# A change to a kernel

A Trainium2 kernel in Tile. Each change is traced through the code before it is run; then its result is given, and at the end why.

## The inputs

From the reference program:

~~~python
D_MODEL = 1024
BATCH = 1
SEQ = 256
DEPTH = 2
CHUNK = 64
N_MEM = 256
ROPE_THETA = 10000.0
LN_EPS = 1e-5
POOL_GROUPS = 4
POOL_GROUP_DIM = 128
POOL_WINDOWS = (2, 4, 8, 16)
POOL_WIDTH = POOL_GROUPS * POOL_GROUP_DIM
ATT_HEADS = 8
ATT_HEAD_DIM = 64
ATT_WIDTH = ATT_HEADS * ATT_HEAD_DIM
IDX_HEADS = 8
IDX_HEAD_DIM = 64
TOPK_MAX = 256
Q_BLOCK = 128
MEM_HEADS = 4
MEM_HEAD_DIM = 128
MEM_WIDTH = MEM_HEADS * MEM_HEAD_DIM
N_BRANCH = 3
BRANCH_WIDTH = 512
IN_WIDTHS = (POOL_WIDTH, ATT_WIDTH, ATT_WIDTH, ATT_WIDTH, IDX_HEADS * IDX_HEAD_DIM,
             IDX_HEAD_DIM, IDX_HEADS, MEM_WIDTH, N_BRANCH * D_MODEL)
D_IN = sum(IN_WIDTHS)
N_EXPERTS = 16
N_GROUPS = 4
EXPERTS_PER_GROUP = N_EXPERTS // N_GROUPS
TOP_K_EXPERTS = 2
GROUP_SCORE_TOPK = 2
D_EXPERT = 512
MOE_BLOCK = 128
DN_ALPHA = (2 * DEPTH) ** 0.25
DN_BETA = (8 * DEPTH) ** -0.25
HEAD_DIM = 64
MIX_WIDTH = D_MODEL
N_HEADS_TOTAL = MIX_WIDTH // HEAD_DIM
SWA_HEADS = N_HEADS_TOTAL // 2
WINDOW = 128
def setup_inputs(seed=0):
    out = dict(first_inputs(seed))
    for name, value in second_inputs(seed + 1).items():
        if name != "x":
            out[name + "_2"] = value
    return out
def setup_inputs(seed=0):
    import zlib
    import numpy as np
    out = dict(_drawn_inputs(seed))
    spreads = {}
    factors = {'b_in': 2.811,
     'pool_scale': 5.107,
     'norm1_2': 3.345,
     'swa_q_norm_2': 8.0,
     'swa_k_norm_2': 8.0,
     'swa_sinks_2': 8.0,
     'fox_q_norm_2': 8.0,
     'fox_k_norm_2': 8.0,
     'mlstm_i_bias_2': 64.0,
     'mlstm_out_norm_2': 7.484}
    for name, (base, spread) in spreads.items():
        noise = np.random.default_rng([zlib.crc32(name.encode()), seed]).standard_normal(out[name].shape)
        drawn = base * np.exp(spread * noise) if base else spread * noise
        out[name] = __import__('jax').numpy.asarray(drawn.astype(out[name].dtype))
    for name, factor in factors.items():
        out[name] = (out[name] * factor).astype(out[name].dtype)
    return out
~~~

## The kernel

This version passes the check below. Parts that the changes do not touch are left out, as marked.

~~~python
import math
from contextlib import ExitStack
import concourse.bass as bass
import concourse.tile as tile
from concourse import mybir
F32 = mybir.dt.float32
F32R = mybir.dt.float32r
BF16 = mybir.dt.bfloat16
I32 = mybir.dt.int32
AF = mybir.ActivationFunctionType
OP = mybir.AluOpType
AX = mybir.AxisListType
EN = mybir.EngineType
PSUM = bass.MemoryType.PSUM
P = 128
S = 256
D = 1024
NB = 2
DEPTH = 2
ALPHA = (2 * DEPTH) ** 0.25
NEG = -1.0e30
CAP = 64
NE = 16
RAW_BUFS = 6
T4 = 6
# ... lines 26 to 35 stand in the diff
    def rows(self, g, n):
        return self.parts[g // 4][:, g % 4:g % 4 + n]
class Kernel:
    def __init__(self, nc, tc, ctx, I, C, out, dbg=None):
        self.nc, self.tc, self.ctx = nc, tc, ctx
        self.I, self.C, self.out = I, C, out
        self.dbg = dbg or {}
        self.cp = ctx.enter_context(tc.tile_pool(name="const", bufs=1))
        self.first_pool = tc.tile_pool(name="const1", bufs=1, side="right")
        self.cp1 = self.first_pool.__enter__()
        self.xp = ctx.enter_context(tc.tile_pool(name="xp", bufs=1))
        self.rawp = ctx.enter_context(tc.tile_pool(name="raw", bufs=RAW_BUFS))
        self.branch_pool = tc.tile_pool(name="branch", bufs=1, reuse_waits="tile")
        self.RB = self.branch_pool.__enter__()
        self.pp = ctx.enter_context(tc.tile_pool(name="pp", bufs=4, space=PSUM))
        self.n = 0
        self.t(self.RB, [P, 8, S], F32, "gate", 1)
        self.consts()
    def nm(self, s):
        self.n += 1
        return f"{s}_{self.n}"
    def t(self, pool, shape, dt, tag, bufs=None):
        return pool.tile(shape, dt, name=self.nm(tag), tag=tag, bufs=bufs)
    def psd(self):
        return self.t(self.pp, [P, 512], F32, "d")
    def psa(self):
        return self.t(self.pp, [P, 512], F32, "a")
    def dump(self, name, ap):
        if name in self.dbg:
            self.nc.sync.dma_start(self.dbg[name], ap)
    def load(self, src, k, pool=None, tag="raw", bufs=None):
        f = src.shape[1]
        parts = []
        for k0 in range(0, k, 4):
            kk = min(4, k - k0)
            r = self.t(pool or self.rawp, [P, kk * f], F32, tag, bufs)
            v = r.rearrange("p (k f) -> p k f", k=kk)
            self.nc.sync.dma_start(v, src[k0 * P:(k0 + kk) * P].rearrange("(k p) f -> p k f", p=P))
            parts.append(v)
        return Chunk(parts, k, f)
    def split(self, src, shape, gain=None):
        nc = self.nc
        hi = self.t(self.wp, shape, F32R, "wh", 3)
        lo = self.t(self.wp, shape, F32R, "wl", 3)
        if gain is None:
            nc.scalar.copy(hi, src)
            nc.vector.tensor_tensor(lo, src, hi, OP.subtract)
        else:
            for k in range(shape[1]):
                g = gain[:, k:k + 1]
                nc.scalar.activation(hi[:, k], src[:, k], AF.Copy, scale=g)
                nc.vector.scalar_tensor_tensor(lo[:, k], src[:, k], g, hi[:, k], OP.mult, OP.subtract)
        return hi, lo
    def mm3(self, ps, sh, sl, mh, ml, start, stop):
        mm = self.nc.tensor.matmul
        mm(ps, sh, mh, start=start, stop=False)
        mm(ps, sh, ml, start=False, stop=False)
        mm(ps, sl, mh, start=False, stop=stop)
    def dense_tok(self, xT, raws, ks=None, pss=None, start=True, stop=True, early=False, late=False, G=2,
                  gain=None):
        xh, xl = xT
        ks = ks or range(0, raws[0].k, G)
        pss = pss or [[self.psd()[:, :r.f] for _ in range(NB)] for r in raws]
        steps = [(g, h) for g in ks for h in range(len(raws))]
        seen = [[not start] * NB for _ in raws]
        left = [[len(ks) * G] * NB for _ in raws]
        def go(g, h, w, b):
            hi, lo = w
            for k in range(g, g + G):
                c = slice(b * P, b * P + P)
                left[h][b] -= 1
                self.mm3(pss[h][b], xh[:, k, c], xl[:, k, c], hi[:, k - g], lo[:, k - g],
                         not seen[h][b], stop and left[h][b] == 0)
                seen[h][b] = True
        while steps:
            n = TAIL if late or early and len(steps) <= TAIL else 1
            late = False
            part = [(g, h, self.split(raws[h].rows(g, G), [P, G, raws[h].f],
                                      None if gain is None else gain[:, g:g + G]))
                    for g, h in steps[:n]]
            steps = steps[n:]
            for b in range(NB):
# ... lines 118 to 123 stand in the diff
        m = f // width
        banks = [(bank or self.psd)() for _ in range((m + 1) // 2)]
        outs = [banks[j // 2][:width, (j % 2) * S:(j % 2) * S + S] for j in range(m)]
        for g in range(0, K, G):
            hi, lo = self.split(raw.rows(g, G), [P, G, f], None if gain is None else gain[:, g:g + G])
            for k in range(g, g + G):
                for j in range(m):
                    c = slice(j * width, (j + 1) * width)
                    self.mm3(outs[j], hi[:, k - g, c], lo[:, k - g, c], xh[:, k], xl[:, k],
                             k == 0 and j % 2 == 0, k == K - 1 and (j % 2 == 1 or j == m - 1))
        return banks, outs
    def transposed(self, x, pool, tag="big", bufs=4):
# ... lines 136 to 138 left out
        for b in range(NB):
            for q in range(2):
                ps = self.psa().rearrange("p (k c) -> p k c", k=4)
                for k in range(4):
                    kk = 4 * q + k
                    nc.tensor.transpose(ps[:, k], x[b][:, kk * P:(kk + 1) * P], self.ident)
                h = hi[:, 4 * q:4 * q + 4, b * P:b * P + P]
                nc.scalar.copy(h, ps)
# ... lines 147 to 156 left out
    def consts(self):
        nc = self.nc
        self.ident = self.cp.tile([P, P], F32, name="ident")
        nc.scalar.dma_start(self.ident, self.C["ident"])
        self.half = self.cp.tile([P, 1], F32, name="half")
        nc.gpsimd.memset(self.half, -0.5)
    def more_consts(self):
# ... lines 164 to 171 left out
        nc.gpsimd.tensor_scalar(self.alpha, self.ident, ALPHA, None, OP.mult)
# ... lines 173 to 238 left out
    def mem_rows(self, w=None):
        nc = self.nc
        mem = self.t(self.RB, [P, NB, D], F32, "br", 3)
# ... lines 242 to 251 left out
    def mem_T(self, mem):
        return self.transposed([mem[:, b] for b in range(NB)], self.RB, "br", 3)
    def mem_kv(self, l, mT, A, wv=None):
        nc = self.nc
        w = self.I["w_mem_kv"][l]
        pss, = self.dense_tok(mT, [wv or self.load(w[:, 512:1024], 8)],
                              pss=[[self.psa() for _ in range(NB)]], late=True)
# ... lines 259 to 263 left out
        for i, bk in enumerate(banks):
            nc.scalar.copy(mkT[:, 2 * i:2 * i + 2], bk.rearrange("p (j c) -> p j c", j=2))
        return mkT, mv
    def proj_tok(self, xT, l, c0, M, tag, bufs):
        bias = self.bcast(M, self.I["b_in"][l, c0:c0 + 512], 512, "bias", 1)
        o = self.t(M, [P, NB, 512], F32, tag, bufs)
        pss, = self.dense_tok(xT, [self.load(self.I["w_in"][l][:, c0:c0 + 512], 8)])
        for b in range(NB):
            self.nc.vector.tensor_tensor(o[:, b], pss[b], bias, OP.add)
        return o
    def indexer(self, iqT, ikT, iw, M):
# ... lines 275 to 278 left out
        for b in range(NB):
# ... lines 280 to 282 left out
            for i0 in range(0, 4, per):
                ps = [self.psa().rearrange("p (h n) -> p h n", h=per) for _ in range(2)]
                for i in range(per):
                    for e in range(2):
                        r = slice(64 * e, 64 * e + 64)
# ... lines 288 to 297 left out
            self.dump(f"score{b}", acc)
            for _ in range(8):
# ... lines 300 to 304 left out
            masks.append(mask)
        return masks
    def pair_scores(self, qT, cols, n, j, m, key):
        sc = [self.psa()[:, 0:m * n].rearrange("p (h n) -> p h n", h=m) for _ in range(2)]
        for hh in range(m):
            for e in range(2):
                r = slice(64 * e, 64 * e + 64)
                self.nc.tensor.matmul(sc[e][:, hh], qT[r, j + hh, cols], key(j + hh, r),
                                      start=True, stop=True)
        return sc
    def weighted(self, po, pr, b, pool, value):
        nc = self.nc
        pt = self.psa().rearrange("p (e k c) -> p e k c", e=2, k=2)[:, :, :b + 1]
        for e in range(2):
            for k in range(b + 1):
# ... lines 320 to 325 stand in the diff
                                 start=(k == 0), stop=(k == b))
    def dsa(self, qT, kT, v, masks, M, A):
        nc = self.nc
        hi, lo = self.branch()
        for b in range(NB):
            n = P * (b + 1)
            cols = slice(b * P, b * P + P)
            po = self.psa().rearrange("p (j c) -> p j c", j=4)
            for j in (0, 2):
                sc = self.pair_scores(qT, cols, n, j, 2, lambda j, r: kT[r, j, :n])
                for hh in range(2):
                    pr = []
                    for e in range(2):
# ... lines 339 to 342 left out
                        pr.append(self.softmax_rows(s, mx, n, A, 0.125))
                    self.weighted(po[:, j + hh], pr, b, A,
                                  lambda e, k: v[:, k, (2 * (j + hh) + e) * 64:][:, :64])
            self.split_out(po, hi[:, :, cols], lo[:, :, cols])
# ... lines 347 to 350 left out
    def mem_att(self, mqT, mkT, mv, M, A):
# ... lines 352 to 354 left out
        for b in range(NB):
            cols = slice(b * P, b * P + P)
            po = self.psa().rearrange("p (j c) -> p j c", j=4)
            for j in range(0, 4, 2):
                sc = self.psa().rearrange("p (h n) -> p h n", h=2)
                for hh in range(2):
                    nc.tensor.matmul(sc[:, hh], mqT[:, j + hh, cols], mkT[:, j + hh],
# ... lines 362 to 364 left out
                pr = [self.softmax_rows(sc[:, hh], mx[:, hh:hh + 1], S, A, scale) for hh in range(2)]
                pt = self.psa().rearrange("p (h k c) -> p h k c", h=2, k=2)
                for hh in range(2):
                    for k in range(2):
                        nc.tensor.transpose(pt[:, hh, k], pr[hh][:, k * P:k * P + P], self.ident)
                pT = self.t(A, [P, 2, 2, P], F32, "pT", 2)
                nc.scalar.copy(pT, pt)
                for hh in range(2):
                    h = j + hh
                    for k in range(2):
                        nc.tensor.matmul(po[:, h], mv[:, k, h * P:h * P + P], pT[:, hh, k],
                                         start=(k == 0), stop=(k == 1))
            self.split_out(po, hi[:, :, cols], lo[:, :, cols])
        return hi, lo
    def pool_branch(self, u, l, M, A):
# ... lines 380 to 382 left out
        rows = self.t(A, [4, P], F32, "psr", 1)
# ... lines 384 to 404 left out
    def gates(self, xT, l, n, gb, M):
        g = self.t(self.RB, [P, 8, S], F32, "gate", 1)
        for h in range(2):
            c0 = 3144 + n * D + h * 512
            _, outs = self.dense_T(xT, self.load(self.I["w_in"][l][:, c0:c0 + 512], 8))
# ... lines 410 to 414 left out
    def merge(self, acc, g, br, l, n, first, M):
        nc = self.nc
        for h in range(2):
            w = self.load(self.I["w_br"][l, n][:, h * 512:h * 512 + 512], 4)
            banks, _ = self.dense_T(br, w)
# ... lines 420 to 429 left out
    def ln_stats(self, st, b):
# ... lines 431 to 434 left out
        mv, rs = self.mv[:, b], self.rs[:, b:b + 1]
# ... lines 436 to 458 left out
    def first_mix(self, l, x, mem):
        nc, tc, I = self.nc, self.tc, self.I
        M, A = self.M, self.A
        mkT, mv = mem
        rows = self.t(M, [28, P], F32, "brow", 1)
        nc.scalar.dma_start(rows, I["b_in"][l, 2632:6216].rearrange("(j p) -> j p", p=P))
        xT = self.transposed([x[:, b] for b in range(NB)], M)
# ... lines 466 to 478 left out
        _, (o72,) = self.dense_T(xT, wik, 72, 4)
        ikw_T = self.t(A, [72, S], F32, "dT", 1)
        nc.scalar.copy(ikw_T, o72)
        ps = self.psa().rearrange("p (b c) -> p b c", b=2)
# ... lines 483 to 493 left out
        ps = self.psa()
# ... lines 495 to 508 left out
        qT = roped(512)
        kT = roped(1024)
# ... lines 511 to 553 left out
        def columns(h, b):
            ps = self.psa().rearrange("p (k c) -> p k c", k=4)
            for k in range(4):
                nc.tensor.transpose(ps[:, k], x[:, b, (4 * h + k) * P:(4 * h + k + 1) * P], self.ident)
            nc.scalar.copy(xr[:, 4 * h:4 * h + 4, b * P:b * P + P], ps)
# ... lines 559 to 567 left out
        def add(h, b):
            nc.gpsimd.tensor_tensor(halves(h, b), halves(h, b), bb[:, h * 512:h * 512 + 512], OP.add)
        pss, = self.dense_tok((mh, ml), [ws[0]])
# ... lines 571 to 574 left out
        pss, = self.dense_tok((mh, ml), [ws[1]], early=True)
# ... lines 576 to 635 left out
        rows = self.A.tile([32, P], F32, name="lnrows")
        for i, n in enumerate(("ln1_g", "ln1_b")):
            nc.sync.dma_start(rows[16 * i:16 * i + 16], self.I[n].rearrange("l (k p) -> (l k) p", p=P))
        ps = self.psa()
        nc.tensor.transpose(ps[:, 0:32], rows, self.ident[:32, :32])
        cols = self.A.tile([P, 2, DEPTH, 8], F32, name="lncols")
        nc.vector.tensor_copy(cols, ps[:, 0:32].rearrange("p (i l k) -> p i l k", i=2, l=DEPTH))
        ps = self.psa()
# ... lines 644 to 650 left out
        ps = self.psa()[:, 0:4 * NE].rearrange("p (i l e) -> p i l e", i=2, l=DEPTH)
# ... lines 652 to 671 left out
        xT = self.t(E, [P, 8, P], F32, tag, 2)
# ... lines 673 to 692 left out
        pr = self.t(E, [P, NB * 4, 6], F32, "rpr", 1)
# ... lines 694 to 720 left out
        rk = self.t(E, sh, F32, "rrk", 1)
# ... lines 722 to 724 left out
    def gate_weights(self, sc, sel, pk, E):
# ... lines 726 to 732 left out
        G = self.t(E, sh, F32, "rG", 1)
# ... lines 734 to 739 left out
    def overflow(self, l, x, acc, rk, G, E):
        nc, I = self.nc, self.I
# ... lines 742 to 745 left out
        for b in range(NB):
            xT = self.token_columns(x, b, E, "y")
            for e in range(NE):
                gate = self.psa()[:, 0:P]
                mm(gate, Go[:, b, e:e + 1].to_broadcast([P, P]), self.ident, start=True, stop=True)
                hT = self.t(E, [P, 4, P], F32, "y", 2)
# ... lines 752 to 770 left out
    def moe(self, l, x, pre):
        nc, tc, I = self.nc, self.tc, self.I
# ... lines 773 to 775 left out
        with tc.tile_pool(name=f"moe{l}", bufs=1, reuse_waits="tile") as E:
# ... lines 777 to 782 left out
            sc, sel, rk, pk = self.route(logits, E, aside)
# ... lines 784 to 799 left out
            def back(p, s):
                ps = self.psa()
                pT = ps[:, 0:S].rearrange("p (b c) -> p b c", b=NB)
                for b in range(NB):
                    nc.tensor.transpose(pT[:, b], s[:, b], self.ident)
                for b in range(NB):
                    mm(ps[:, S:S + 2], s[:, b], G[:, b, 2 * p:2 * p + 2], start=(b == 0), stop=(b == 1))
                sT = self.t(E, [P, NB, P], F32R, "selT", 1)
                nc.scalar.copy(sT, pT)
# ... lines 809 to 812 left out
            def hidden(w, g_):
                hs = []
                for i in range(2):
# ... lines 816 to 820 left out
                    hs.append(ps)
# ... lines 822 to 825 left out
            def turned(sl):
                ps = self.psa()
                for k in range(4):
                    nc.tensor.transpose(ps[:, k * P:k * P + P], sl[:, k * P:k * P + P], self.ident)
                nc.scalar.copy(sl, ps)
                return sl.rearrange("p (k c) -> p k c", k=4)
            def result(p, w, hT, sT, gsl):
                ys = []
                for h in range(2):
                    ps = self.psa()
                    for k in range(4):
                        for a in range(2):
                            mm(ps[64 * a:64 * a + 64], hT[:, k, 64 * a:64 * a + 64],
# ... lines 839 to 842 left out
                    ys.append(y)
# ... lines 844 to 849 left out
            mT = None
# ... lines 851 to 854 left out
            G, most = self.gate_weights(sc, sel, pk, E)
            nxt = [self.expert_weights(l, 1, n) for n in ("w1", "w3")]
            if not NOFALL:
                n = nc.values_load(most[0:1, 0:1], min_val=0, max_val=S)
# ... lines 859 to 872 stand in the diff
                if p < 7:
                    s = slots(p + 1)
                    g_ = gather(s)
                result(p, w[2], hT, sT, gsl)
        self.R3_.__exit__(None, None, None)
        self.R2_.__exit__(None, None, None)
        return acc, (g, bb), mT
    def last_norm(self, r, g, b, out):
        nc = self.nc
        st = [self.t(self.cp, [P, 2, 6], F32, "bst", 2) for _ in range(NB)]
# ... lines 883 to 902 left out
    def gain_columns(self):
        nc = self.nc
        rows = self.t(self.cp, [32, P], F32, "grows", 1)
        for i, n in enumerate(("norm1_2", "norm2_2")):
            nc.gpsimd.dma_start(rows[16 * i:16 * i + 16], self.I[n].rearrange("l (k p) -> (l k) p", p=P))
        ps = self.psa()
        nc.tensor.transpose(ps[:, 0:32], rows, self.ident[:32, :32])
        cols = self.t(self.cp, [P, 2, DEPTH, 8], F32, "gcols", 1)
        nc.vector.tensor_copy(cols, ps[:, 0:32].rearrange("p (i l k) -> p i l k", i=2, l=DEPTH))
        self.gains = cols
    def layer_params(self, l):
        nc, I, N = self.nc, self.I, self.C2
        gq = self.bcast(N, I["swa_q_norm_2"][l], 64, "gq", 1, nc.scalar)
        gk = self.bcast(N, I["swa_k_norm_2"][l], 64, "gk", 1, nc.scalar)
        fg = self.t(N, [P, 2, 64], F32, "fg", 1)
        nc.scalar.dma_start(fg[:, 0], I["fox_q_norm_2"][l].partition_broadcast(P))
        nc.scalar.dma_start(fg[:, 1], I["fox_k_norm_2"][l].partition_broadcast(P))
        nc.gpsimd.tensor_scalar(fg[:, 0], fg[:, 0], 0.125, None, OP.mult)
        sinks = self.bcast(N, I["swa_sinks_2"][l], 8, "sinks", 1, nc.scalar)
        fb = self.t(N, [P, 8], F32, "fbias", 1)
        nc.scalar.dma_start(fb[:, 0:4], I["fox_f_bias_2"][l].partition_broadcast(P))
        nc.scalar.dma_start(fb[:, 4:8], I["mlstm_f_bias_2"][l].partition_broadcast(P))
        ibias = self.bcast(N, I["mlstm_i_bias_2"][l], 4, "ibias", 1, nc.scalar)
        og = self.bcast(N, I["mlstm_out_norm_2"][l].rearrange("h d -> (h d)"), 256, "og", 1, nc.scalar)
        nc.gpsimd.tensor_scalar(og, og, 0.5, None, OP.mult)
        tabs = {}
        for name, g in (("q", gq), ("k", gk)):
# ... lines 930 to 932 left out
            nc.gpsimd.tensor_tensor(c, self.cos2, g[:, None, :].to_broadcast([P, NB, 64]), OP.mult)
            nc.gpsimd.tensor_tensor(s_[:, :, 0:32], self.sin2[:, :, 0:32],
                                    g[:, None, 32:64].to_broadcast(sh), OP.mult)
            nc.gpsimd.tensor_tensor(s_[:, :, 32:64], self.sin2[:, :, 32:64],
                                    g[:, None, 0:32].to_broadcast(sh), OP.mult)
            tabs[name] = (c, s_)
        return tabs, fg, sinks, fb, ibias, og
    def mean_squares(self, x, pool):
        nc = self.nc
        ms = []
        for b in range(NB):
# ... lines 944 to 947 left out
            ms.append(ss)
        return ms
    def head_rstd(self, z, heads, N, tag, eps=1e-6):
        nc = self.nc
        sq = self.t(N, [P, 640], F32, "junk", 1)[:, :heads * 64]
        nc.scalar.activation(sq, z, AF.Square)
        v = self.t(N, [P, heads], F32, tag + "v", 2)
        nc.vector.tensor_reduce(v, sq.rearrange("p (h d) -> p h d", d=64), AX.X, OP.add)
        nc.vector.tensor_scalar(v, v, 1.0 / 64, eps, OP.mult, OP.add)
        y = self.t(N, [P, heads], F32, tag + "y", 2)
        nc.gpsimd.tensor_tensor(y, v, self.half.to_broadcast([P, heads]), OP.pow)
        return y
# ... lines 960 to 976 left out
    def second_layer(self, l, x, last):
        nc, tc, I = self.nc, self.tc, self.I
        with ExitStack() as es:
# ... lines 980 to 982 left out
            g1, g2 = self.gains[:, 0, l], self.gains[:, 1, l]
            z = self.t(N, [P, NB, 2572], F32, "z", 1)
            hT = self.transposed([x[:, b] for b in range(NB)], N)
            rs = []
            def project(c0, w):
# ... lines 988 to 993 stand in the diff
            yl = self.t(N, [P, 8, S], F32R, "big", 4)
            project(1536, 512)
            if l == 0:
                self.second_constants()
# ... lines 998 to 1013 stand in the diff
                    nc.vector.tensor_tensor(x[:, b, c], x[:, b, c], pss[h][b], OP.add)
            if not last:
                self.next_params = self.layer_params(l + 1)
            hT = self.transposed([x[:, b] for b in range(NB)], N)
            ms = self.mean_squares(x, N)
            acc = [[self.psa() for _ in range(NB)] for _ in range(2)]
            def up(j):
                banks, _ = self.dense_T(hT, self.load(I["w_ff1_2"][l][:, j * 512:j * 512 + 512], 8),
                                        gain=g2)
                uh = self.t(N, [P, 4, S], F32R, "s4", 4)
                ul = self.t(N, [P, 4, S], F32R, "s4", 4)
                for i, bk in enumerate(banks):
# ... lines 1026 to 1029 left out
                    o = slice(2 * i, 2 * i + 2)
                    nc.scalar.copy(uh[:, o], uv)
                    nc.vector.tensor_tensor(ul[:, o], uv, uh[:, o], OP.subtract)
                return uh, ul
            def down(j, u):
                w = [self.load(I["w_ff2_2"][l][j * 512:j * 512 + 512, h * 512:h * 512 + 512], 4)
                     for h in range(2)]
                self.dense_tok(u, w, pss=acc,
                               start=(j == 0), stop=(j == 7), early=(j == 7))
            us = [up(0)]
            for j in range(8):
                if j < 7:
                    us.append(up(j + 1))
                down(j, us[j])
            for b in range(NB):
                inv = self.t(N, [P, 1], F32, "inv", 2)
                nc.vector.reciprocal(inv, ms[b])
                for h in range(2):
                    c = slice(h * 512, h * 512 + 512)
                    nc.vector.scalar_tensor_tensor(x[:, b, c], acc[h][b], inv, x[:, b, c],
# ... lines 1050 to 1093 stand in the diff
                        nc.vector.tensor_tensor_reduce(s[:, h], sc[e][:, hh], mask, 1.0, -3.0e38,
                                                       OP.add, OP.max, mx[:, h:h + 1])
            nc.vector.tensor_tensor(mx, mx, rqs[b], OP.mult)
            nc.vector.tensor_tensor(mx, mx, sinks, OP.max)
            sk = self.t(N, [P, 8], F32, "ask", 2)
            nc.vector.tensor_tensor(sk, sinks, mx, OP.subtract)
            nc.scalar.activation(sk, sk, AF.Exp)
            nc.vector.tensor_scalar(mx, mx, -1.0, None, OP.mult)
            ss.append(s)
            mxs.append(mx)
            sks.append(sk)
        for b in range(NB):
            cols = slice(b * P, b * P + P)
            po = self.psa().rearrange("p (j c) -> p j c", j=4)
            s, sm = ss[b], self.t(N, [P, 8], F32, "asm", 2)
            for j in range(4):
                g = slice(2 * j, 2 * j + 2)
                for h in (2 * j, 2 * j + 1):
# ... lines 1112 to 1120 stand in the diff
        if more is not None:
            nc.vector.tensor_tensor(sm, sm, more, OP.add)
# ... lines 1123 to 1129 stand in the diff
        nc.vector.tensor_tensor(lf[:, :, 0:4], z[:, :, 1536:1540],
                                fb[:, None, 0:4].to_broadcast(sh), OP.add)
        nc.vector.tensor_tensor(lf[:, :, 4:8], z[:, :, 2312:2316],
                                fb[:, None, 4:8].to_broadcast(sh), OP.add)
# ... lines 1134 to 1139 stand in the diff
        nc.tensor.matmul(ps[:, 8:16], self.trii, lf[:, 1], start=False, stop=True)
        cum = self.t(N, [P, NB, 8], F32, "cum", 1)
        nc.vector.tensor_copy(cum, ps[:, 0:16].rearrange("p (b h) -> p b h", b=NB))
        rows = self.t(N, [P, NB, P], F32, "grows", 1)
        nc.gpsimd.memset(rows, 0.0)
# ... lines 1145 to 1161 stand in the diff
            nc.vector.tensor_tensor(qk.rearrange("p (h d) -> p h d", d=64),
                                    z[:, b, 768:1280].rearrange("p (h d) -> p h d", d=64),
# ... lines 1164 to 1173 stand in the diff
            po = self.psa().rearrange("p (j c) -> p j c", j=4)
            s = self.t(N, [P, 4, S], F32, "sh", 2)[:, :, :n]
            mx = self.t(N, [P, 4], F32, "bmx", 2)
            sc = [self.psa()[:, 0:2 * n].rearrange("p (h n) -> p h n", h=2) for _ in range(2)]
            halves = (slice(0, 64), slice(64, 128))
            for j in range(2):
                for e, r in enumerate(halves):
                    nc.tensor.matmul(sc[e][:, j], qkT[r, j, cols], qkT[r, 2 + j, :n],
                                     start=True, stop=False)
# ... lines 1183 to 1188 stand in the diff
                                                   OP.add, OP.max, mx[:, h:h + 1])
            nc.vector.tensor_scalar(mx, mx, -1.0, None, OP.mult)
            sm = self.t(N, [P, 4], F32, "bsm", 2)
            for j in range(2):
                g = slice(2 * j, 2 * j + 2)
                for h in (2 * j, 2 * j + 1):
# ... lines 1195 to 1211 stand in the diff
            s = self.t(N, [P, 4, S], F32, "sh", 2)[:, :, :n]
            mx = self.t(N, [P, 4], F32, "cmx", 2)
            sc = [self.psa()[:, 0:2 * n].rearrange("p (h n) -> p h n", h=2) for _ in range(2)]
            halves = (slice(0, 64), slice(64, 128))
            for j in range(2):
                for e, r in enumerate(halves):
                    nc.tensor.matmul(sc[e][:, j], self.row_of(4 + 2 * j + e, r), cT[r, :n],
# ... lines 1219 to 1223 left out
            nc.vector.tensor_tensor(low, mx, B[:, b], OP.add)
            nc.scalar.activation(low, low, AF.Exp, scale=-1.0)
            nc.vector.tensor_scalar(mx, mx, -1.0, None, OP.mult)
# ... lines 1227 to 1232 stand in the diff
                                               OP.mult, OP.add, den[:, h:h + 1])
            nc.scalar.activation(den, den, AF.Abs)
            nc.vector.tensor_tensor(den, den, low, OP.max)
# ... lines 1236 to 1247 stand in the diff
                    for k in range(b + 1):
                        nc.tensor.matmul(po[:, h], pT[:, e, k], z[:, k, v0:v0 + 64],
                                         start=(k == 0), stop=(k == b))
            hn = self.t(N, [P, 4, 64], F32, "chn", 1)
            bc = [P, 4, 64]
            nc.vector.tensor_tensor(hn, po, den[:, :, None].to_broadcast(bc), OP.mult)
            rs = self.head_rstd(hn.rearrange("p h d -> p (h d)"), 4, N, "cr")
            gt = self.t(N, [P, 256], F32, "cgt", 1)
            nc.scalar.activation(gt, z[:, b, 2316:2572], AF.Tanh, scale=0.5)
            nc.vector.scalar_tensor_tensor(gt, gt, 1.0, og, OP.add, OP.mult)
# ... lines 1258 to 1263 stand in the diff
            self.split_out(ps[:, 0:2], yh[:, 6:8, cols], yl[:, 6:8, cols])
def constants():
    import numpy as np
    c = {}
    c["ident"] = np.eye(P, dtype=np.float32)
    s, t = np.arange(S)[:, None], np.arange(S)[None, :]
    pt = np.zeros((P, 4, 384), np.float32)
    for g, w in enumerate((2, 4, 8, 16)):
        m = ((s <= t) & (s > t - w)) / np.minimum(t + 1, w) - (s == t)
        m = m.astype(np.float32)
        pt[:, g, 0:S] = m[:P]
        pt[:, g, S:] = m[P:, P:]
    c["poolT"] = pt
# ... lines 1277 to 1280 left out
    rows = [np.arange(1, CAP + 1), 10000.0 ** (-np.arange(32) / 32)]
    rows = np.concatenate(rows).astype(np.float32)
    c["k1"] = np.concatenate([tri, np.tile(rows, (P, 1))], 1)
    pos = np.arange(S, dtype=np.float32)[:, None] * rows[None, 64:]
# ... lines 1285 to 1295 left out
_INS = [
    "x", "mem", "positions", "w_in", "b_in", "pool_w", "pool_scale", "w_mem_kv", "w_br", "w_out",
    "ln1_g", "ln1_b", "w_router", "router_bias", "w1", "w3", "w2", "ln2_g", "ln2_b", "norm1_2",
    "w_in_2", "swa_q_norm_2", "swa_k_norm_2", "swa_sinks_2", "fox_q_norm_2", "fox_k_norm_2",
    "fox_f_bias_2", "mlstm_i_bias_2", "mlstm_f_bias_2", "mlstm_out_norm_2", "w_out_2", "norm2_2",
    "w_ff1_2", "w_ff2_2",
]
def build(nc, tc, I, C, out):
    with ExitStack() as ctx:
# ... lines 1305 to 1307 left out
        rows, wv = k.mem_rows(I["w_mem_kv"][0][:, 512:1024])
        mT = k.mem_T(rows)
        mem = k.mem_kv(0, mT, k.A, wv)
# ... lines 1311 to 1314 left out
        for l in range(DEPTH - 1):
            acc, norm, mT = k.moe(l, x, k.first_mix(l, x, mem))
            k.first_pools(l + 1)
            mem = k.mem_kv(l + 1, mT, k.A)
            k.last_norm(acc, *norm, x)
        acc, norm, _ = k.moe(DEPTH - 1, x, k.first_mix(DEPTH - 1, x, mem))
# ... lines 1321 to 1333 left out
    arrays, I, C = {}, {}, {}
# ... lines 1335 to 1346 left out
~~~

## The check

Each version is built for the chip and then run in the instruction-level simulator with its race detector on. The run must end, and the outputs must be finite and agree with the reference within bounds. A version can fail by a data race, a semaphore race, a deadlock, NaN or inf, wrong values, a read of memory that it has not written, or a refusal by the build. The simulator fills memory that was never written with NaN and refuses most reads of bytes that still belong to an earlier tile. Tile gives a tile its slot at its first write; tiles of one tag take their slots in the order in which the code first writes them, while other ready work may be reordered; a deadlock over slots is found when the kernel is built.

## Change 1, to the kernel above

~~~diff
--- before.py
+++ after.py
@@ -26,10 +26,17 @@
 RAW2 = 7
 RAW3 = 5
 TAIL = 3
+FILL = [5, 2, 1, 2, 2, 0, 1, 6,   0, 0, 0, 1, 2, 1,   1, 1, 2, 1]
+PM = 6
+PT = 7
 HP = 300
 LAST = 60
 NOFALL = False
 LIM = CAP
+class Job:
+    def __init__(self, xT, load, halves, ks, gain=None, pss=None, start=True, stop=True, after=lambda pss: None):
+        self.xT, self.load, self.halves, self.ks, self.gain = xT, load, halves, ks, gain
+        self.pss, self.start, self.stop, self.after = pss, start, stop, after
 class Chunk:
     def __init__(self, parts, k, f):
         self.parts, self.k, self.f = parts, k, f
@@ -118,6 +125,40 @@
                 for g, h, w in part:
                     go(g, h, w, b)
         return pss
+    def woven(self, jobs):
+        G = 2
+        for j in jobs:
+            j.raws = None
+        steps = [(j, g, h) for j in jobs for g in j.ks for h in range(j.halves)]
+        def prepare(i):
+            if i == len(steps):
+                return None
+            j, g, h = steps[i]
+            for n in jobs[:jobs.index(j) + 2]:
+                if n.raws is None:
+                    n.raws = n.load()
+            return self.split(j.raws[h].rows(g, G), [P, G, j.raws[h].f],
+                              None if j.gain is None else j.gain[:, g:g + G])
+        w = prepare(0)
+        yield
+        seen = set()
+        for i, (j, g, h) in enumerate(steps):
+            ahead = prepare(i + 1)
+            if j.pss is None:
+                j.pss = [[self.psd()[:, :j.raws[h].f] for _ in range(NB)] for _ in range(j.halves)]
+            xh, xl = j.xT
+            last = j.stop and all(t[0] is not j or t[2] != h for t in steps[i + 1:])
+            for k in range(G):
+                for b in range(NB):
+                    c = slice(b * P, b * P + P)
+                    ps = j.pss[h][b]
+                    self.mm3(ps, xh[:, g + k, c], xl[:, g + k, c], w[0][:, k], w[1][:, k],
+                             j.start and (id(j), h, b) not in seen, last and k == G - 1)
+                    seen.add((id(j), h, b))
+                    if k == G - 1 and b == NB - 1 and (i + 1 == len(steps) or steps[i + 1][0] is not j):
+                        j.after(j.pss)
+                    yield
+            w = ahead
     def dense_T(self, xT, raw, width=P, G=2, bank=None, gain=None):
         xh, xl = xT
         K, f = raw.k, raw.f
@@ -320,6 +361,19 @@
                 nc.tensor.transpose(pt[:, e, k], pr[e][:, k * P:k * P + P], self.ident)
         pT = self.t(pool, [P, 2, 2, P], F32, "pT", 2)[:, :, :b + 1]
         nc.scalar.copy(pT, pt)
+        for k in range(b + 1):
+            for e in range(2):
+                nc.tensor.matmul(po[64 * e:64 * e + 64], value(e, k), pT[:, e, k],
+                                 start=(k == 0), stop=(k == b))
+    def weighted_parts(self, po, pr, b, pool, value, fill):
+        nc = self.nc
+        pt = self.psa().rearrange("p (e k c) -> p e k c", e=2, k=2)[:, :, :b + 1]
+        for e in range(2):
+            for k in range(b + 1):
+                nc.tensor.transpose(pt[:, e, k], pr[e][:, k * P:k * P + P], self.ident)
+        pT = self.t(pool, [P, 2, 2, P], F32, "pT", 2)[:, :, :b + 1]
+        nc.scalar.copy(pT, pt)
+        yield fill
         for k in range(b + 1):
             for e in range(2):
                 nc.tensor.matmul(po[64 * e:64 * e + 64], value(e, k), pT[:, e, k],
@@ -859,14 +913,14 @@
                 with tc.If(n > LIM):
                     self.overflow(l, x, acc, rk, G, E)
             for p in range(8):
-                if p == 5 and l < DEPTH - 1:
+                if p == PM and l < DEPTH - 1:
                     mem, _ = self.mem_rows()
                 w = pre if p == 0 else nxt if p == 1 else []
                 w += [self.expert_weights(l, p, n) for n in ("w1", "w3", "w2")[len(w):]]
                 if p == 6:
                     g, bb = self.ln_rows(I["ln2_g"][l], I["ln2_b"][l])
-                    if l < DEPTH - 1:
-                        mT = self.mem_T(mem)
+                if p == PT and l < DEPTH - 1:
+                    mT = self.mem_T(mem)
                 sl = hidden(w, g_)
                 sT, gsl = back(p, s)
                 hT = turned(sl)
@@ -988,6 +1042,8 @@
                 pss, = self.dense_tok(hT, [self.load(I["w_in_2"][l][:, c0:c0 + w], 8)], late=(c0 == 1536), gain=g1)
                 if not rs:
                     rs.extend(self.power(m, N, "rms") for m in self.mean_squares(x, N))
+                land(c0, w, pss)
+            def land(c0, w, pss):
                 nc.scalar.activation(z[:, 0, c0:c0 + w], pss[0], AF.Copy, scale=rs[0])
                 nc.vector.tensor_scalar(z[:, 1, c0:c0 + w], pss[1], rs[1], None, OP.mult)
             yh = self.t(N, [P, 8, S], F32R, "big", 4)
@@ -998,16 +1054,43 @@
             tabs, fg, sinks, fb, ibias, og = self.next_params
             project(2048, 262)
             project(2310, 262)
-            cT, ig, B = self.gate_rows(z, fb, ibias, N)
-            self.mlstm(z, cT, B, og, yh, yl, N)
-            project(0, 512)
-            project(512, 512)
-            self.swa(z, tabs, sinks, yh, yl, N)
-            project(1024, 512)
-            self.fox(z, fg, cT, yh, yl, N)
-            self.dump(f"yh{l}", yh.bitcast(F32))
-            raws = [self.load(I["w_out_2"][l][:, h * 512:h * 512 + 512], 8) for h in range(2)]
-            pss = self.dense_tok((yh, yl), raws, ks=(6, 0, 2, 4), early=True)
+            def columns(c0):
+                return lambda: [self.load(I["w_in_2"][l][:, c0:c0 + 512], 8)]
+            sw, fx = {}, {}
+            def after0(pss):
+                land(0, 512, pss[0])
+                self.swa_q(z, tabs, sw, N)
+            def after512(pss):
+                land(512, 512, pss[0])
+                self.swa_k(z, tabs, sw, N)
+            def after1024(pss):
+                land(1024, 512, pss[0])
+                self.fox_qk(z, fg, fx, N)
+            raws = []
+            def w_out():
+                if not raws:
+                    raws.extend(self.load(I["w_out_2"][l][:, h * 512:h * 512 + 512], 8) for h in range(2))
+                return raws
+            every = range(0, 8, 2)
+            out = Job((yh, yl), w_out, 2, (6,), stop=False)
+            more = Job((yh, yl), w_out, 2, (0, 2), start=False, stop=False)
+            out.after = lambda pss: setattr(more, "pss", pss)
+            work = self.woven([Job(hT, columns(0), 1, every, g1, after=after0),
+                               Job(hT, columns(512), 1, every, g1, after=after512),
+                               Job(hT, columns(1024), 1, every, g1, after=after1024),
+                               out, more])
+            next(work)
+            with tc.manual_schedule(engines={EN.PE}):
+                cT = [None] * 3
+                for part in (self.gate_rows(z, fb, ibias, cT, N), self.mlstm(z, cT, og, yh, yl, N),
+                             self.swa(z, sw, sinks, yh, yl, N), self.fox(z, fx, cT, yh, yl, N)):
+                    for n in part:
+                        for _ in range(n):
+                            next(work, None)
+                for _ in work:
+                    pass
+                self.dump(f"yh{l}", yh.bitcast(F32))
+                pss = self.dense_tok((yh, yl), raws, ks=(4,), pss=more.pss, start=False, early=True)
             for b in range(NB):
                 for h in range(2):
                     c = slice(h * 512, h * 512 + 512)
@@ -1050,44 +1133,61 @@
                                                    OP.mult, OP.add)
                     if last:
                         nc.sync.dma_start(self.out[0, b * P:b * P + P, c], x[:, b, c])
-    def swa(self, z, tabs, sinks, yh, yl, N):
-        nc = self.nc
-        qT = self.t(N, [P, 4, S], F32, "s4", 4)
-        kT = self.t(N, [P, 2, S], F32, "akT", 1)
-        rqs = []
-        for b in range(NB):
-            rs = self.head_rstd(z[:, b, 0:640], 10, N, "ar")
-            rq = self.t(N, [P, 8], F32, "arq", 2)
-            nc.vector.tensor_scalar(rq, rs[:, 0:8], 0.125, None, OP.mult)
-            rqs.append(rq)
+    def swa_q(self, z, tabs, sw, N):
+        nc = self.nc
+        sw["rq"], sw["q"] = [], []
+        for b in range(NB):
+            rs = self.head_rstd(z[:, b, 0:512], 8, N, "ar")
             qr = self.t(N, [P, 512], F32, "row2", 2)
             self.rope(qr.rearrange("p (h d) -> p h d", d=64),
                       z[:, b, 0:512].rearrange("p (h d) -> p h d", d=64),
                       tabs["q"][0][:, b], tabs["q"][1][:, b], N, 8)
+            rq = self.t(N, [P, 8], F32, "arq", 2)
+            nc.vector.tensor_scalar(rq, rs, 0.125, None, OP.mult)
+            sw["rq"].append(rq)
+            sw["q"].append(qr)
+    def swa_k(self, z, tabs, sw, N):
+        nc = self.nc
+        sw["k"] = []
+        for b in range(NB):
+            rs = self.head_rstd(z[:, b, 512:640], 2, N, "ak")
             kr = self.t(N, [P, 2, 64], F32, "akr", 2)
             self.rope(kr, z[:, b, 512:640].rearrange("p (h d) -> p h d", d=64),
                       tabs["k"][0][:, b], tabs["k"][1][:, b], N, 2)
             kk = self.t(N, [P, 2, 2, 64], F32, "akk", 2)
-            rk = rs[:, 8:10, None].to_broadcast([P, 2, 64])
-            nc.vector.tensor_tensor(kk[:, :, 0], kr, rk, OP.mult)
-            nc.gpsimd.tensor_copy(kk[:, :, 1], kk[:, :, 0])
+            rk = rs[:, :, None].to_broadcast([P, 2, 64])
+            for i in range(2):
+                nc.vector.tensor_tensor(kk[:, :, i], kr, rk, OP.mult)
+            sw["k"].append(kk)
+    def swa(self, z, sw, sinks, yh, yl, N):
+        nc = self.nc
+        qT = self.t(N, [P, 4, S], F32, "s4", 4)
+        kT = self.t(N, [P, 2, S], F32, "akT", 1)
+        rqs = sw["rq"]
+        for b in range(NB):
             cols = slice(b * P, b * P + P)
             ps = self.psa().rearrange("p (k c) -> p k c", k=4)
             for k in range(4):
-                nc.tensor.transpose(ps[:, k], qr[:, k * P:k * P + P], self.ident)
+                nc.tensor.transpose(ps[:, k], sw["q"][b][:, k * P:k * P + P], self.ident)
             nc.scalar.copy(qT[:, :, cols], ps)
+            yield FILL[8]
+        for b in range(NB):
+            cols = slice(b * P, b * P + P)
             ps = self.psa().rearrange("p (k c) -> p k c", k=4)
             for k in range(2):
-                nc.tensor.transpose(ps[:, k], kk[:, k].rearrange("p a d -> p (a d)"), self.ident)
+                nc.tensor.transpose(ps[:, k], sw["k"][b][:, k].rearrange("p a d -> p (a d)"), self.ident)
             nc.scalar.copy(kT[:, :, cols], ps[:, 0:2])
+            yield FILL[9]
         ss, mxs, sks = [], [], []
         for b in range(NB):
             n = P * (b + 1)
             mask = self.cm if b == 0 else self.swm
+            yield FILL[10]
             s = self.t(N, [P, 8, n], F32, f"sall{b}", 1)
             mx = self.t(N, [P, 8], F32, "amx", 2)
             for j in (0, 2):
                 sc = self.pair_scores(qT, slice(b * P, b * P + P), n, j, 2, lambda j, r: kT[r, j // 2, :n])
+                yield FILL[11]
                 for hh in range(2):
                     for e in range(2):
                         h = 2 * (j + hh) + e
@@ -1112,9 +1212,10 @@
                     nc.scalar.activation(s[:, h], s[:, h], AF.Exp, bias=mxs[b][:, h:h + 1],
                                          scale=rqs[b][:, h:h + 1], accum_out=sm[:, h:h + 1])
                 self.over_sum(s[:, g], sm[:, g], sks[b][:, g])
+                yield FILL[12]
                 v0 = 640 + 64 * (j // 2)
-                self.weighted(po[:, j], [s[:, 2 * j], s[:, 2 * j + 1]], b, N,
-                              lambda e, k: z[:, k, v0:v0 + 64])
+                yield from self.weighted_parts(po[:, j], [s[:, 2 * j], s[:, 2 * j + 1]], b, N,
+                                               lambda e, k: z[:, k, v0:v0 + 64], FILL[13])
             self.split_out(po, yh[:, 0:4, cols], yl[:, 0:4, cols])
     def over_sum(self, s, sm, more=None):
         nc = self.nc
@@ -1123,7 +1224,7 @@
         nc.vector.reciprocal(sm, sm)
         nc.scalar.activation(s[:, 0], s[:, 0], AF.Copy, scale=sm[:, 0:1])
         nc.vector.tensor_scalar(s[:, 1], s[:, 1], sm[:, 1:2], None, OP.mult)
-    def gate_rows(self, z, fb, ibias, N):
+    def gate_rows(self, z, fb, ibias, out, N):
         nc = self.nc
         lf = self.t(N, [P, NB, 8], F32, "lf", 1)
         sh = [P, NB, 4]
@@ -1134,6 +1235,7 @@
         self.log_sigmoid(lf, [P, NB, 8], N)
         ig = self.t(N, sh, F32, "ig", 1)
         nc.vector.tensor_tensor(ig, z[:, :, 2308:2312], ibias[:, None, :].to_broadcast(sh), OP.add)
+        yield FILL[0]
         ps = self.psa()
         nc.tensor.matmul(ps[:, 0:8], self.trii, lf[:, 0], start=True, stop=True)
         nc.tensor.matmul(ps[:, 8:16], self.onesf, lf[:, 0], start=True, stop=False)
@@ -1145,17 +1247,18 @@
         for o in (0, 64):
             nc.vector.tensor_scalar(rows[:, :, o:o + 4], cum[:, :, 0:4], -1.0, None, OP.mult)
             nc.vector.tensor_tensor(rows[:, :, o + 4:o + 8], ig, cum[:, :, 4:8], OP.subtract)
+        yield FILL[1]
         ps = self.psa()
         for b in range(NB):
             nc.tensor.transpose(ps[:, b * P:b * P + P], rows[:, b], self.ident)
         cT = self.t(N, [P, S], F32, "cT", 1)
         nc.vector.tensor_copy(cT, ps[:, 0:S])
-        return cT, ig, cum[:, :, 4:8]
+        out[:] = cT, ig, cum[:, :, 4:8]
     def row_of(self, h, r):
         return self.ident[r, r.start + h:r.start + h + 1].to_broadcast([64, P])
-    def fox(self, z, fg, cT, yh, yl, N):
-        nc = self.nc
-        qkT = self.t(N, [P, 4, S], F32, "s4", 4)
+    def fox_qk(self, z, fg, fx, N):
+        nc = self.nc
+        fx["qk"] = []
         for b in range(NB):
             rs = self.head_rstd(z[:, b, 768:1280], 8, N, "br")
             qk = self.t(N, [P, 512], F32, "row2", 2)
@@ -1164,10 +1267,18 @@
                                     rs[:, :, None].to_broadcast([P, 8, 64]), OP.mult)
             q4 = qk.rearrange("p (i h d) -> p i h d", i=2, d=64)
             nc.vector.tensor_tensor(q4, q4, fg[:, :, None, :].to_broadcast([P, 2, 4, 64]), OP.mult)
+            fx["qk"].append(qk)
+    def fox(self, z, fx, gates, yh, yl, N):
+        nc = self.nc
+        cT = gates[0]
+        qkT = self.t(N, [P, 4, S], F32, "s4", 4)
+        for b in range(NB):
+            qk = fx["qk"][b]
             ps = self.psa().rearrange("p (k c) -> p k c", k=4)
             for k in range(4):
                 nc.tensor.transpose(ps[:, k], qk[:, k * P:k * P + P], self.ident)
             nc.scalar.copy(qkT[:, :, b * P:b * P + P], ps)
+            yield FILL[14]
         for b in range(NB):
             n = P * (b + 1)
             cols = slice(b * P, b * P + P)
@@ -1183,6 +1294,7 @@
                 for e, r in enumerate(halves):
                     nc.tensor.matmul(sc[e][:, j], self.row_of(2 * j + e, r), cT[r, :n],
                                      start=False, stop=True)
+                yield FILL[15]
                 for e in range(2):
                     h = 2 * j + e
                     nc.vector.tensor_tensor_reduce(s[:, h], sc[e][:, j], self.cz[:, S - n:], 1.0, -3.0e38,
@@ -1195,17 +1307,21 @@
                     nc.scalar.activation(s[:, h], s[:, h], AF.Exp, bias=mx[:, h:h + 1],
                                          accum_out=sm[:, h:h + 1])
                 self.over_sum(s[:, g], sm[:, g])
-                self.weighted(po[:, j], [s[:, 2 * j], s[:, 2 * j + 1]], b, N,
-                              lambda e, k: z[:, k, 1280 + 64 * (2 * j + e):][:, :64])
+                yield FILL[16]
+                yield from self.weighted_parts(po[:, j], [s[:, 2 * j], s[:, 2 * j + 1]], b, N,
+                                               lambda e, k: z[:, k, 1280 + 64 * (2 * j + e):][:, :64],
+                                               FILL[17])
             self.split_out(po[:, 0:2], yh[:, 4:6, cols], yl[:, 4:6, cols])
-    def mlstm(self, z, cT, B, og, yh, yl, N):
-        nc = self.nc
+    def mlstm(self, z, gates, og, yh, yl, N):
+        nc = self.nc
+        cT, _, B = gates
         qkT = self.t(N, [P, 4, S], F32, "s4", 4)
         for b in range(NB):
             ps = self.psa().rearrange("p (k c) -> p k c", k=4)
             for k in range(4):
                 nc.tensor.transpose(ps[:, k], z[:, b, 1540 + k * P:1540 + k * P + P], self.ident)
             nc.scalar.copy(qkT[:, :, b * P:b * P + P], ps)
+        yield FILL[2]
         for b in range(NB):
             n = P * (b + 1)
             cols = slice(b * P, b * P + P)
@@ -1227,6 +1343,7 @@
             for h in range(4):
                 nc.scalar.activation(s[:, h], s[:, h], AF.Exp, bias=mx[:, h:h + 1])
             den = self.t(N, [P, 4], F32, "cden", 2)
+            yield FILL[3]
             sc = self.pair_scores(qkT, cols, n, 0, 2, lambda j, r: qkT[r, 2 + j, :n])
             for h in range(4):
                 nc.vector.tensor_tensor_reduce(s[:, h], sc[h % 2][:, h // 2], s[:, h], 0.125, 0.0,
@@ -1236,12 +1353,14 @@
             nc.vector.reciprocal(den, den)
             po = self.psa()[:, 0:256].rearrange("p (h d) -> p h d", d=64)
             for j in range(2):
+                yield FILL[4 + j]
                 pt = self.psa().rearrange("p (h k c) -> p h k c", h=2, k=2)[:, :, :b + 1]
                 for e in range(2):
                     for k in range(b + 1):
                         nc.tensor.transpose(pt[:, e, k], s[:, 2 * j + e, k * P:k * P + P], self.ident)
                 pT = self.t(N, [P, 2, 2, P], F32, "pT", 2)[:, :, :b + 1]
                 nc.scalar.copy(pT, pt)
+                yield FILL[6]
                 for e in range(2):
                     h = 2 * j + e
                     v0 = 2052 + 64 * h
@@ -1258,6 +1377,7 @@
             nc.vector.tensor_tensor(hn, hn, rs[:, :, None].to_broadcast(bc), OP.mult)
             hf = hn.rearrange("p h d -> p (h d)")
             nc.vector.tensor_tensor(hf, hf, gt, OP.mult)
+            yield FILL[7]
             ps = self.psa().rearrange("p (k c) -> p k c", k=4)
             for k in range(2):
                 nc.tensor.transpose(ps[:, k], hf[:, k * P:k * P + P], self.ident)
~~~

### Trace

1. The hunks in order:
- Constants: `FILL` (18 counts), `PM`, `PT`, class `Job`.
- `woven`: a generator; psum tag "d", tags "wh"/"wl", raw loads.
- `weighted_parts`: as `weighted`, with one yield between the `pT` copy and the matmuls.
- `moe`: `mem_rows` moves from p=5 to p=6, `mem_T` from p=6 to p=7.
- `second_layer`: `land` is split out; five jobs are woven under `manual_schedule` on PE; the final `dense_tok` has `ks=(4,)`.
- `swa` is split into `swa_q`, `swa_k` and `swa`, with tags "row2", "arq", "akk" and "s4".
- `gate_rows` is a generator returning through `out[:]`.
- `fox` is split into `fox_qk` and `fox`.
- `mlstm` unpacks `gates` and yields.

2. `moe`. `mem` is written at p == 6 and read at p == 7, both under `l < DEPTH - 1`; the range is 8. Each name exists before its read. Both use tag "br" in the same order as before.

3. Units of `woven`. `next(work)` runs `prepare(0)` and stops at the bare `yield`. After that each `next` runs one `mm3` and yields. One step has G * NB = 4 units, in the order (k0,b0), (k0,b1), (k1,b0), (k1,b1). A column job has ks 0, 2, 4, 6 and one half, so 16 units. `out` has one g and two halves, so 8. `more` has g = 0, 2 and two halves, so 16. Ranges: job 0 is 1-16, job 1 is 17-32, job 2 is 33-48, `out` is 49-56, `more` is 57-72.

4. Do `sw` and `cT` exist when read? Generator bodies run only at first iteration, so `cT, _, B = gates` runs after `out[:] = cT, ig, cum[:, :, 4:8]`. `gate_rows` yields 5 + 2 = 7. `mlstm` yields `FILL[2]` = 1 once; per b it yields 2 (`FILL[3]`), 2 + 1 (j=0), 0 + 1 (j=1) and 6 (`FILL[7]`), which is 12. The total is 7 + 1 + 24 = 32. Unit 32 is job 1's last, and `j.after(j.pss)` stands before its `yield`. So `after0` and `after512` have both been traced when `swa` starts at `rqs = sw["rq"]`. z columns 0-1023 have landed, which covers the values from 640.

5. PSUM tag "d" has 4 slots. Jobs 0 and 1 take two each; job 2 takes the two that job 0's `land` releases; `out` takes four, after the landings of jobs 1 and 2. Those landings need only earlier PE matmuls and `rs`, so no cycle shows. `more.pss` is set at unit 56 by `out.after`, before unit 57. `more` has start=False, so its matmuls add to `out`'s groups, and the closing `dense_tok` uses start=False with default stop. Each group owns a bank, and the `start` is on the first matmul alone.

6. Raw slots: 6, and an 8-chunk load of width 512 takes two. `prepare` for job 0 loads jobs 0 and 1 (4 tiles), and the step to job 1 loads job 2 (6). The step to job 2 loads four `w_out` tiles, waiting on job 0's and job 1's splits, which come earlier. `w_out` returns the same list for `more`. That is consistent.

7. Tag "row2", two slots: `swa_q` writes two, and `swa` transposes both near its start (units around 32, since `FILL[8]` = 0). `fox_qk` writes the next two at unit 48. The readers of the first two precede it in PE order. Lines of `rope` are left out.

8. Does `out` read written chunks? It has g = 6, so chunks 6 and 7 of `yh`. `mlstm` writes them through `self.split_out(ps[:, 0:2], yh[:, 6:8, cols], yl[:, 6:8, cols])` for both b, finished by unit 32. Units 49-56 come later. That holds.

9. Does `more` read written chunks? At g = 0 it reads `xh[:, g + k, c]`, with c = 0:128 for b=0 and 128:256 for b=1. The writer of chunks 0-3 is `self.split_out(po, yh[:, 0:4, cols], yl[:, 0:4, cols])`, at the end of each b in `swa`'s second loop. Count `swa`: `FILL[8]`, `[9]` and `[10]` are 0. `FILL[11]` = 1 for j in (0, 2) and two b gives units 33-36. In the second loop every j gives `FILL[12]` = 2 and `FILL[13]` = 1.
- b=0: j=0 gives 37-39, j=1 gives 40-42, j=2 gives 43-45, j=3 gives 46-48. Then `split_out` writes columns 0:128.
- b=1: j=0 gives 49-51, j=1 gives 52-54, j=2 gives 55-57, j=3 gives 58-60. Only then does `split_out` write columns 128:256.

Unit 57 (k0,b0) reads `yh[:, 0, 0:128]`, already written. Unit 58 (k0,b1) reads `yh[:, 0, 128:256]` and `yl` at the same place while j=3 of b=1 is still in its softmax. Unit 60 does the same with chunk 1.

10. Could something else write those bytes or hold unit 58 back? `mlstm` wrote chunks 6:8 only, and `swa` b=0 wrote columns 0:128 only. Dependencies come from accesses already traced, so a writer traced later gives unit 58 nothing to wait on; it makes `split_out` of b=1 wait for the read instead. `manual_schedule(engines={EN.PE})` names the very engine of unit 58. Moreover po of b=1 needs the j=3 matmuls, which follow unit 60 in PE code order. The bytes of `yh` in that region have therefore no write by this tile when read. They are either fresh memory or left from an earlier tile on those bytes, and the simulator refuses such a read.

11. The remaining place: `fox` yields 2 + 4 + 8 + 4 = 18, so 60 + 18 = 78 exceeds 72; `next(work, None)` absorbs the excess. `after1024` ran at unit 48, before `fox` reads `fx["qk"]`. The final g = 4 reads chunks 4 and 5 after `fox` ends. Those are sound.

12. Weighing: nothing in the printed lines points to a slot cycle or a race. The certain fault, on every schedule and already in the first pass through `second_layer`, is that units 58 and 60 read `yh`/`yl` columns 128:256 before `swa` writes them. The forecast is a refused read of unwritten or stale bytes; NaN in the output or wrong values would only follow from it.

Verdict before the run: it reads memory that it has not written, or goes out of bounds (chance of passing: 4 in 100).

### Result

The version read memory that it had not written, or went out of bounds.

~~~text
RuntimeError: Attempt to read data for sbuf tensor big_3716_17333 (id: 2789) accessed memory that's potentially conflicting with
  - raw3_3662_17024 (line 65, 
~~~

## Trying a fix

Step 9 of the trace already found this: units 58 and 60 read columns 128:256 of `yh` and `yl`, tag "big", before `split_out` of b=1 in `swa`. The message's `big_3716_17333` fits such a read, over bytes still belonging to `raw3_3662_17024`; the message is cut there.

~~~diff
--- before.py
+++ after.py
@@ -27,5 +27,5 @@
 RAW3 = 5
 TAIL = 3
-FILL = [5, 2, 1, 2, 2, 0, 1, 6,   0, 0, 0, 1, 2, 1,   1, 1, 2, 1]
+FILL = [5, 2, 1, 2, 2, 0, 1, 6,   0, 0, 0, 1, 1, 1,   1, 1, 2, 1]
 PM = 6
 PT = 7
~~~

With `FILL[12]` at 1, `swa` takes 4 + 8 + 8 = 20 units and ends at unit 52, so both `split_out` calls are traced before unit 57, the first of `more`. `fox` then takes units 53 to 70 and the drain the last two. `after1024` still runs at unit 48, inside `swa`. The "d" slots change hands in the same order. A fault in left-out lines remains the risk. Chance of passing: 88 in 100.

The patched version passed the check.

The passing run confirms that the count was the fault; it was not run on a chip, and left-out lines were not guessed at. The patch cures it: both `swa` writes are traced before the first unit of `more`. It gives up one filler unit at each of the eight `FILL[12]` places. `FILL[11]` at 0 would also do by count, with `swa` ending at unit 56, but that was not run.

## Why change 1 failed

Left to Tile, in straight code like this, a read traced before its writer does not depend on it; the rule comes from the code and the refused read. Before the change, the whole output projection was traced after `swa` and `fox` had returned, so code order protected these lines. On a chip (not run) the matmul would add products of leftover bytes into the sums that are added to `x`, so the result would be harmed too.

The trace in hindsight. The forecast was right. Steps 3, 4, 9 and 10 decided it, and they hold. The `raw3` tile in the message is of another tag than the `raw` tiles that step 6 counts, so it does not bear on that count. Step 7 rested partly on left-out lines of `rope`. On step 10's doubt, the message points to an earlier tile's bytes rather than fresh memory. That unit 58 is the first bad read is likely rather than shown. Only one fault was named, and the patched version lacks it.

To carry over. When filler matmuls are drawn from a generator by counts, number the units across all parts and check that each unit reading a tile comes after the code that writes those exact chunks and columns, for each b separately.
